# A change to a kernel

A Trainium2 kernel in raw Bass. Each change is traced through the code before it is run; then its result is given, and at the end why.

## The inputs

From the reference program:

~~~python
D_MODEL = 1024
BATCH = 1
SEQ = 512
DEPTH = 1
DEC_BATCH = 1
DEC_SEQ = 512
PAST_LEN = 128
GRID_W = 64
N_MIXERS = 3
EPS = 1e-6
NA_HEADS = 16
NA_HEAD_DIM = D_MODEL // NA_HEADS
NA_MAX_KH = 8
NA_KW = 16
POOL_WINDOWS = (2, 4, 8, 16)
POOL_GROUPS = 4
POOL_GROUP_DIM = D_MODEL // POOL_GROUPS
GLA_HEADS = 4
GLA_DK = D_MODEL // 2
GLA_DV = D_MODEL
GLA_HEAD_K = GLA_DK // GLA_HEADS
GLA_HEAD_V = GLA_DV // GLA_HEADS
GLA_GATE_RANK = 16
GLA_GATE_TAU = 16.0
GLA_CHUNK = 64
GLA_IN_WIDTH = 2 * GLA_DK + 2 * GLA_DV + 2 * GLA_GATE_RANK
N_EXPERTS = 16
EC_CAPACITY = 2
D_EXPERT = 2048
kernel_name = 'hybrid_bidir_encoder_na_pool_gla_ec'
_drawn_inputs = setup_inputs
def setup_inputs(seed: int = 0) -> dict:
    key = jax.random.key(seed)
    ks = jax.random.split(key, 24)
    n_a, n_b, n_c = _mixer_counts()
    nrm = jax.random.normal
    f32 = jnp.float32
    return {
        'x_prompt': nrm(ks[0], (BATCH, SEQ, D_MODEL), f32),
        'x_sample': nrm(ks[1], (DEC_BATCH, DEC_SEQ, D_MODEL), f32),
        'norm_mix_g': 1.0 + 0.02 * nrm(ks[2], (DEPTH, D_MODEL), f32),
        'norm_ffn_g': 1.0 + 0.02 * nrm(ks[3], (DEPTH, D_MODEL), f32),
        'final_norm_g': 1.0 + 0.02 * nrm(ks[4], (D_MODEL,), f32),
        'na_w_qkv': nrm(ks[5], (n_a, D_MODEL, 3 * D_MODEL), f32) * D_MODEL ** -0.5,
        'na_rpb': 0.02 * nrm(ks[6], (n_a, NA_HEADS, 2 * NA_MAX_KH - 1, 2 * NA_KW - 1), f32),
        'na_w_o': nrm(ks[7], (n_a, D_MODEL, D_MODEL), f32) * D_MODEL ** -0.5,
        'pool_w': nrm(ks[8], (n_b, POOL_GROUPS, POOL_GROUP_DIM, POOL_GROUP_DIM), f32) * POOL_GROUP_DIM ** -0.5,
        'pool_scale': 1.0 + 0.02 * nrm(ks[9], (n_b, D_MODEL), f32),
        'gla_w_in': nrm(ks[10], (n_c, D_MODEL, GLA_IN_WIDTH), f32) * D_MODEL ** -0.5,
        'gla_w_gate_f': nrm(ks[11], (n_c, GLA_GATE_RANK, GLA_DK), f32) * GLA_GATE_RANK ** -0.5,
        'gla_b_gate_f': 0.1 * nrm(ks[12], (n_c, GLA_DK), f32),
        'gla_w_gate_b': nrm(ks[13], (n_c, GLA_GATE_RANK, GLA_DK), f32) * GLA_GATE_RANK ** -0.5,
        'gla_b_gate_b': 0.1 * nrm(ks[14], (n_c, GLA_DK), f32),
        'gla_norm_g': 1.0 + 0.02 * nrm(ks[15], (n_c, GLA_DV), f32),
        'gla_w_o': nrm(ks[16], (n_c, GLA_DV, D_MODEL), f32) * GLA_DV ** -0.5,
        'router_w': nrm(ks[17], (DEPTH, D_MODEL, N_EXPERTS), f32) * D_MODEL ** -0.5,
        'moe_w_gate': nrm(ks[18], (DEPTH, N_EXPERTS, D_MODEL, D_EXPERT), f32) * D_MODEL ** -0.5,
        'moe_w_up': nrm(ks[19], (DEPTH, N_EXPERTS, D_MODEL, D_EXPERT), f32) * D_MODEL ** -0.5,
        'moe_w_down': nrm(ks[20], (DEPTH, N_EXPERTS, D_EXPERT, D_MODEL), f32) * D_EXPERT ** -0.5,
    }
def setup_inputs(seed=0):
    import zlib
    import numpy as np
    out = dict(_drawn_inputs(seed))
    spreads = {}
    factors = {'norm_mix_g': 5.91, 'norm_ffn_g': 3.479, 'final_norm_g': 2.87, 'na_rpb': 7.863}
    for name, (base, spread) in spreads.items():
        noise = np.random.default_rng([zlib.crc32(name.encode()), seed]).standard_normal(out[name].shape)
        drawn = base * np.exp(spread * noise) if base else spread * noise
        out[name] = __import__('jax').numpy.asarray(drawn.astype(out[name].dtype))
    for name, factor in factors.items():
        out[name] = (out[name] * factor).astype(out[name].dtype)
    return out
~~~

## The kernel

This version passes the check below. Parts that the changes do not touch are left out, as marked.

~~~python
import numpy as np
import concourse.bass as bass
from concourse import mybir
from contextlib import ExitStack
F32 = mybir.dt.float32
F32R = mybir.dt.float32r
U32 = mybir.dt.uint32
ALU = mybir.AluOpType
ACT = mybir.ActivationFunctionType
AX = mybir.AxisListType
P = 128
D = 1024
T = 512
TRUNKS = 2
GRID_W = 64
ROWS = T // GRID_W
KW = 16
KH = 8
HEADS = 16
HD = D // HEADS
# ... lines 21 to 25 left out
KC = D // P
TILES = T // P
QCOLS = GRID_W // TILES
# ... lines 29 to 34 stand in the diff
RAW_SLOTS = 8
SLOTS = 4
PAIR = 2048
HALF = F // 2
BANK = 512
LINE = 512
# ... lines 41 to 53 stand in the diff
SLOT = {"pre": dict(q=0, k=1), "first": dict(v=2, q=3, k=0), "inner": dict(v=1, w=2, q=3, k=0), "last": dict(v=1, w=2, o=3)}
FRONT_PAIRS = TRUNKS * len(PAIRS)
# ... lines 56 to 62 stand in the diff
    pre, first, inner, last = (sum(k == bank for _, k in STAGES[n]) for n in ("pre", "first", "inner", "last"))
    at = b * (pre + first + (GROUPS - 2) * inner + last)
    if g is None:
        return at
    return at + pre + {"first": 0, "inner": first + (g - 1) * inner, "last": first + (GROUPS - 2) * inner}[stage_name(g)]
def turn(b, g, job):
    jobs = STAGES["pre" if g is None else stage_name(g)]
    at = [n for n, _ in jobs].index(job)
    bank = jobs[at][1]
    return bank, jobs_before(b, g, bank) + sum(k == bank for _, k in jobs[:at])
# ... lines 73 to 76 left out
def encoder_kernel(nc, x, g_mix, g_ffn_col, g_ffn, g_fin, w_qkv, bias, w_o, router_w, w_gate, w_up, w_down, identity, token_numbers, y):
# ... lines 78 to 81 left out
    with ExitStack() as ctx:
        def sb(name, shape, dt=F32):
            return ctx.enter_context(nc.sbuf_tensor(name, shape, dt))
        def sem(name):
            return ctx.enter_context(nc.semaphore(name))
        ident = sb("ident", [P, P])
# ... lines 88 to 98 left out
        nmx = sb("nmx", [P, 2, TILES])
        psum_row = sb("psum_row", [P, 2, TILES])
        rinv = sb("rinv", [P, 2, TILES])
# ... lines 102 to 110 left out
        def sb_line(name, shape, dt=F32):
            return ctx.enter_context(nc.sbuf_tensor(name, shape, dt, align_bytes=LINE))
        with ExitStack() as front:
            ut_high = front.enter_context(nc.sbuf_tensor("ut_high", [P, KC * T], F32R, align_bytes=LINE))
# ... lines 115 to 122 left out
        arena = sb_line("arena", [P, TILES, D])
        early = sb_line("early", [P, TILES * D])
        v = sb_line("v", [P, TILES, GC])
        v_off = sb_line("v_off", [P, TILES - 1, GC])
        bias_sb = sb_line("bias_sb", [P, 2, 3, WIN])
        ot_high = sb_line("ot_high", [P, 2, T], F32R)
# ... lines 129 to 138 stand in the diff
        affw = v_off[0:TRUNKS * E, 0:2, :].rearrange("e a n -> e (a n)")
        xg = xh[:, 0, :]
        raws = [raw[:, j, :] for j in range(SLOTS)] + [raw_more[:, 0, :], raw_more[:, 1, :],
                                                       early[:, 0:PAIR], early[:, PAIR:2 * PAIR]]
# ... lines 143 to 149 left out
        ps = ctx.enter_context(nc.psum_tensor("ps", [P, 8 * BANK], F32))
        def bank(b, n=1):
            return ps[:, b * BANK:(b + n) * BANK]
        const_in = sem("const_in")
        rw_in = sem("rw_in")
        bias_in = [sem(f"bias_in{s}") for s in range(2)]
# ... lines 156 to 158 left out
        full = {k: sem(f"full{k}") for k in (0, 1, 5)}
        free = {k: sem(f"free{k}") for k in (0, 1, 5)}
# ... lines 161 to 167 left out
        h_in = [sem(f"h_in{c}") for c in range(TRUNKS)]
        y_out = sem("y_out")
# ... lines 170 to 176 stand in the diff
        rstd_f = sem("rstd_f")
        ssq_h = sem("ssq_h")
# ... lines 179 to 185 left out
        xt_front = sem("xt_front")
# ... lines 187 to 189 left out
        max_done = sem("max_done")
        nmx_done = sem("nmx_done")
        exp_done = sem("exp_done")
        pt_mm = sem("pt_mm")
# ... lines 194 to 200 stand in the diff
        rt_used = sem("rt_used")
        rw_done = sem("rw_done")
# ... lines 203 to 228 left out
        def pairs_before(e):
            return SLOTS * (body_q(e, 0) - FRONT_Q)
        def wait_full(eng, b, g, job):
            bank, before = turn(b, g, job)
            eng.wait_ge(full[bank], before + 1)
            return bank
        def wait_copied(eng, b, g, job):
            bank, before = turn(b, g, job)
            eng.wait_ge(free[bank], before + 1)
        def head_count(b, g):
            return HEADS * b + GROUP * g
        @block.sync
        def _(sp):
            def load(q, j, src):
                if not (isinstance(q, int) and q == 0):
                    sp.wait_ge(rest_done, SLOTS * (q - 1) + j + 1)
                sp.dma_start(raw[:, j, :].rearrange("p (k n) -> p k n", k=src.shape[1]), src).then_inc(raw_in[j], 16)
# ... lines 246 to 250 left out
            def load_pair(e, i, src):
                sp.wait_ge(rest_done, SLOTS * (body_q(e, i) - RAW_SLOTS // SLOTS) + i % SLOTS + 1)
                r = i % RAW_SLOTS
                sp.dma_start(raws[r].rearrange("p (k n) -> p k n", k=src.shape[1]), src).then_inc(raw_in[r], 16)
            def load_first(i):
                if i < SLOTS:
                    return load(FRONT_Q, i, gate_up_rows(0, 0, i))
                if i < SLOTS + 2:
                    sp.wait_ge(voff_in, 32 * TRUNKS * GROUPS)
# ... lines 260 to 266 stand in the diff
                if n >= FRONT_PAIRS:
                    return load_first(n - FRONT_PAIRS)
                what, g = PAIRS[n % len(PAIRS)]
                if what == "w":
                    src = wo_v[:, 2 * g:2 * g + 2, :]
                else:
# ... lines 273 to 285 stand in the diff
            sp.dma_start(g_col[:, :], g_mix).then_inc(const_in, 16)
            for n in range(SLOTS):
# ... lines 288 to 309 stand in the diff
            with sp.Fori(0, E - 1) as e:
                load_run(e, 0, gate_up_rows, e, 1, GU_PAIRS)
# ... lines 312 to 317 left out
            sp.wait_ge(scattered, 16 * (E - 1))
            sp.wait_ge(u_out, 32 * TRUNKS)
            sp.wait_ge(rest_done, SLOTS * body_q(E - 1, RAW_SLOTS + 1) + 2)
            for c in range(TRUNKS):
                sp.dma_start(h_rows[c][:, :, :], h_dram[c * T:(c + 1) * T, :].rearrange("(i p) d -> p i d", p=P)).then_inc(h_in[c], 16)
            for n, t in enumerate(FIN_VECTOR):
                sp.wait_ge(fin_done, n + 1)
                sp.dma_start(y[t * P:(t + 1) * P, :], h_rows[t // TILES][:, t % TILES, :]).then_inc(y_out, 16)
            sp.wait_ge(y_out, 16 * TRUNKS * TILES)
        @block.gpsimd
        def _(pool):
            def load_grow(g):
                pool.dma_start(grow[:, :], g.broadcast_to([P, D])).then_inc(grow_in, 16)
            def rows_of(buf, dram, b, lo=0, hi=TILES):
                return buf[:, lo:hi, :], dram[b * T + lo * P:b * T + hi * P, :].rearrange("(i p) d -> p i d", p=P)
            pool.wait_ge(xe_in[0][TILES - 1], 16)
# ... lines 334 to 342 stand in the diff
                    pool.dma_start(*rows_of(xh, x, b)).then_inc(xh_in, 16)
# ... lines 344 to 351 stand in the diff
                out, src = rows_of(xh, h_dram, b)
                pool.dma_start(src, out).then_inc(h_out, 16)
                pool.wait_ge(grow_in, 16)
                for i in range(TILES):
                    pool.wait_ge(scaled, TILES * b + i + 1)
                    nc.gpsimd.tensor_tensor(arena[:, i, :], arena[:, i, :], grow[:, :], ALU.mult).then_inc(xs_done, 1)
# ... lines 358 to 381 left out
            for n, t in enumerate(FIN_POOL):
                pool.wait_ge(fin_scaled, n + 1)
                row = h_rows[t // TILES][:, t % TILES, :]
                nc.gpsimd.tensor_tensor(row, row, grow[:, :], ALU.mult).then_inc(fin_pool, 1)
        @block.scalar
        def _(act):
            def high(q, j):
                act.wait_ge(raw_in[j], 16 * (q + 1))
                nc.scalar.copy(w_high[:, j, :], raw[:, j, :]).then_inc(high_done, 1)
# ... lines 391 to 393 left out
                act.wait_ge(var_done, c + 1)
                nc.scalar.activation(sdev[:, TILES * c:TILES * (c + 1)], var[:, TILES * c:TILES * (c + 1)], ACT.Sqrt).then_inc(sdev_done, 1)
# ... lines 396 to 402 stand in the diff
                nc.scalar.copy(pt[:, 512:1024], bank(3)).then_inc(pt_act, 1)
            def copy_v(b, g, part):
                k = wait_full(act, b, g, f"v{part}")
                nc.scalar.copy(v[:, 2 * part:2 * part + 2, :].rearrange("p i n -> p (i n)"), bank(k)).then_inc(free[k], 1)
            def shift_v(b, g):
                wait_copied(act, b, g, "v0")
                wait_copied(act, b, g, "v1")
                act.dma_start(v_off[0:HD, :, :], v[HD:P, 0:TILES - 1, :]).then_inc(voff_in, 16)
# ... lines 411 to 422 stand in the diff
            def x_squares(b, i):
                act.wait_ge(xe_in[b][i], 16)
                if i:
                    act.wait_ge(ssq_xa, 2 * b + 1)
                square(b, early_t, i, arena[:, 0, :], ssq_xa)
            def split_x(b):
                for kc in range(KC):
                    act.wait_ge(xt_front, KC * b + kc + 1)
                    nc.scalar.activation(ut_high[:, kc * T:(kc + 1) * T], bank(NORM_BANKS[kc % 4]), ACT.Copy,
                                         scale=g_col[:, kc:kc + 1]).then_inc(uth_done, 1)
# ... lines 433 to 442 left out
            def copy_h(b, i):
                act.wait_ge(rt_mm, TILES * b + i + 1)
                nc.scalar.copy(rt[i % 2][:, 0:BANK], bank(ROUTER_BANKS[i % 2])).then_inc(rt_act, 1)
            def scale_h(b):
                act.wait_ge(rstd_done, b + 1)
                act.wait_ge(rt_used, TILES * (b + 1))
                for i in range(TILES):
                    at = TILES * (TRUNKS + b) + i
                    nc.scalar.activation(arena[:, i, :], xh[:, i, :], ACT.Copy, scale=rstd[:, at:at + 1]).then_inc(scaled, 1)
            def exp_logits(b):
                act.wait_ge(lg_step, 3 * (b + 1))
                nc.scalar.activation(lg[:, :, :], lg[:, :, :], ACT.Exp).then_inc(lexp_done, 1)
            def group(b, g):
                A = head_count(b, g)
                kind = stage_name(g)
                at = SLOTS * b + g + 1
                exponentials(A, 0)
# ... lines 460 to 487 stand in the diff
            root(0)
            high(0, 0)
# ... lines 490 to 571 left out
            for n, t in enumerate(FIN_POOL):
                c, i = t // TILES, t % TILES
                act.wait_ge(rstd_f, c + 1)
                nc.scalar.activation(h_rows[c][:, i, :], h_rows[c][:, i, :], ACT.Copy,
                                     scale=rstd[:, TILES * (4 + c) + i:TILES * (4 + c) + i + 1]).then_inc(fin_scaled, 1)
# ... lines 577 to 580 left out
        def _(dve):
            def rest(q, j, r=None):
                dve.wait_ge(high_done, SLOTS * q + j + 1)
                nc.vector.tensor_tensor(w_rest[:, j, :], raws[j if r is None else r], w_high[:, j, :].bitcast(F32), ALU.subtract).then_inc(rest_done, 1)
            def one_over_rms(c):
# ... lines 586 to 591 left out
                nc.vector.tensor_scalar(var[:, cols], ssq[:, cols], 1.0 / D, EPS, ALU.mult, ALU.add).then_inc(var_done, 1)
# ... lines 593 to 596 left out
                nc.vector.tensor_tensor(newt[:, 1, cols], newt[:, 0, cols], newt[:, 0, cols], ALU.mult).then_inc(norm_step, 1)
                dve.wait_ge(norm_step, n + 2)
                nc.vector.tensor_tensor(newt[:, 2, cols], newt[:, 1, cols], var[:, cols], ALU.mult).then_inc(norm_step, 1)
                dve.wait_ge(norm_step, n + 3)
                nc.vector.tensor_scalar(newt[:, 1, cols], newt[:, 2, cols], -0.5, 1.5, ALU.mult, ALU.add).then_inc(norm_step, 1)
                dve.wait_ge(norm_step, n + 4)
                done = (rstd_x, rstd_done, rstd_f)[c // TRUNKS]
                nc.vector.tensor_tensor(rstd[:, cols], newt[:, 0, cols], newt[:, 1, cols], ALU.mult).then_inc(done, 1)
                dve.wait_ge(done, c % TRUNKS + 1)
            def normalise(c, dst, src, i, done):
# ... lines 607 to 640 stand in the diff
                    part = xh[:, n // 2, (n % 2) * BANK:(n % 2 + 1) * BANK]
                    nc.vector.tensor_tensor(part, bank(k), part, ALU.add).then_inc(free[k], 1)
            def x_squares(b, i):
# ... lines 644 to 647 left out
                nc.vector.tensor_tensor_reduce(out=arena[:, 2, :], in0=early_t[:, i, :], in1=early_t[:, i, :], scale=1.0,
                                               scalar=0.0, op0=ALU.mult, op1=ALU.add, accum_out=ssq[:, at:at + 1]).then_inc(ssq_xd, 1)
            def x_scale(b):
                for i in range(TILES):
                    nc.vector.tensor_scalar(early_t[:, i, :], early_t[:, i, :], rstd[:, TILES * b + i:TILES * b + i + 1], None,
                                            ALU.mult).then_inc(xe_done, 1)
            def copy_h(b, i):
                dve.wait_ge(rt_mm, TILES * b + i + 1)
                nc.vector.tensor_copy(rt[i % 2][:, BANK:2 * BANK], bank(ROUTER_BANKS[i % 2] + 1)).then_inc(rt_dve, 1)
            def split_x(b):
                for kc in range(KC):
                    dve.wait_ge(uth_done, KC * b + kc + 1)
                    nc.vector.scalar_tensor_tensor(out=ut_rest[:, kc * T:(kc + 1) * T], in0=bank(NORM_BANKS[kc % 4]),
# ... lines 661 to 719 stand in the diff
                    copy_h(b, 1)
                    if b + 1 < TRUNKS:
                        x_squares(b + 1, 1)
                    add_out(b, g, "o", 5, 7)
# ... lines 724 to 841 left out
            for t in range(TRUNKS * TILES):
                row = h_rows[t // TILES][:, t % TILES, :]
# ... lines 844 to 854 left out
        def _(pe):
            def products(terms):
                for part in range(3):
                    for out, lh, lr, rh, rr, start, stop in terms:
                        lhs, rhs = ((lh, rh), (lh, rr), (lr, rh))[part]
                        done = nc.tensor.matmul(out, lhs, rhs, start=start and part == 0, stop=stop and part == 2)
                return done
            def w(j, lo, n):
                return w_high[:, j, lo:lo + n], w_rest[:, j, lo:lo + n]
            def open_job(b, g, job):
                bank_, before = turn(b, g, job)
                if not (isinstance(before, int) and before == 0):
                    pe.wait_ge(free[bank_], before)
                return bank_
            def pair_ready(n):
                pe.wait_ge(rest_done, n + 1)
            def project_t(b, g, job, n):
                k = open_job(b, g, job)
                if job[1] == "0":
                    pair_ready(n)
                m = int(job[1])
                for kc in range(KC):
                    if g is None and job == "q0":
                        pe.wait_ge(utr_done, KC * b + kc + 1)
                    at = slice(kc * T, (kc + 1) * T)
                    last = products([(bank(k), *w(SLOT["pre" if g is None else stage_name(g)][job[0]], kc * GC + m * P, P),
                                      ut_high[:, at], ut_rest[:, at], kc == 0, kc == KC - 1)])
                last.then_inc(full[k], 1)
            def project_v(b, g, part, n):
                k = open_job(b, g, f"v{part}")
                if part == 0:
                    pair_ready(n)
                for i in (2 * part, 2 * part + 1):
                    for kc in range(KC):
                        at = slice(kc * T + i * P, kc * T + (i + 1) * P)
                        last = products([(bank(k)[:, (i % 2) * GC:(i % 2 + 1) * GC], ut_high[:, at], ut_rest[:, at],
                                          *w(SLOT[stage_name(g)]["v"], kc * GC, GC), kc == 0, kc == KC - 1)])
                last.then_inc(full[k], 1)
            def project_out(b, g, what, lo, hi, n):
                if lo == 0:
                    pair_ready(n)
                for t in range(lo, hi):
                    k = open_job(b, g, f"{what}{t}")
                    i, half = t // 2, t % 2
                    for f in range(2):
# ... lines 900 to 994 stand in the diff
                        project_out(b, g, "o", 2 * i + 1, min(2 * i + 3, 2 * TILES), n + 2)
                        logits(b, i - 1)
                        turn_h(b, i)
                    logits(b, TILES - 1)
            def turn_h(b, i):
                wait_copied(pe, b, GROUPS - 1, f"o{2 * i}")
                wait_copied(pe, b, GROUPS - 1, f"o{2 * i + 1}")
# ... lines 1002 to 1015 left out
            def turn_x(b):
                pe.wait_ge(xe_done, TILES * (b + 1))
                for kc in range(KC):
                    if kc >= len(NORM_BANKS):
                        pe.wait_ge(utr_done, KC * b + kc - len(NORM_BANKS) + 1)
                    for i in range(TILES):
                        last = nc.tensor.transpose(bank(NORM_BANKS[kc % 4])[:, i * P:(i + 1) * P], early_t[:, i, kc * P:(kc + 1) * P], ident[:, :])
# ... lines 1023 to 1035 stand in the diff
                with pe.Fori(1, GROUPS - 1) as g:
                    group(b, g)
                group(b, GROUPS - 1)
# ... lines 1039 to 1155 left out
~~~

## The check

Each version is built for the chip and then run in the instruction-level simulator with its race detector on. The run must end, and the outputs must be finite and agree with the reference within bounds. A version can fail by a data race, a semaphore race, a deadlock, NaN or inf, wrong values, a read of memory that it has not written, or a refusal by the build. The simulator fills memory that was never written with NaN and refuses most reads of bytes that still belong to an earlier tile.

## Change 1, to the kernel above

~~~diff
--- before.py
+++ after.py
@@ -29,6 +29,8 @@
 WIN = 2 * P
 WIN_COL = [min(max(QCOLS * i - KW // 2, 0), GRID_W - WIN // ROWS) for i in range(TILES)]
 KIND = [0, 1, 1, 2]
+PAIRED = 2
+HALF_TILES = TILES // 2
 GROUP = 4
 GROUPS = HEADS // GROUP
 GC = GROUP * HD
@@ -41,13 +43,13 @@
 FRONT_Q = TRUNKS * GROUPS
 GU_PAIRS = 8
 D_PAIRS = 4
-OUT_JOBS = [(f"w{n}", b) for n, b in enumerate((0, 1, 5, 0, 1, 5, 0, 1))]
+OUT_JOBS = [(f"w{n}", b) for n, b in enumerate((5, 0, 1, 5, 0, 1, 5, 0))]
+QK_JOBS = [("q0", 5), ("k0", 0), ("q1", 1), ("k1", 5)]
 STAGES = {
-    "pre": [("q0", 0), ("q1", 1), ("k0", 0), ("k1", 1)],
-    "first": [("v0", 5), ("v1", 0), ("q0", 1), ("q1", 5), ("k0", 0), ("k1", 1), ("t0", 5), ("t1", 0)],
-    "inner": [("v0", 1), ("v1", 5), *OUT_JOBS, ("q0", 5), ("q1", 0), ("k0", 1), ("t0", 5), ("t1", 0), ("k1", 1)],
-    "last": [("v0", 1), ("v1", 5), *OUT_JOBS, ("t0", 5), ("t1", 0),
-             *[(f"o{n}", b) for n, b in enumerate((1, 5, 0, 1, 5, 0, 1, 5))]],
+    "pre": QK_JOBS,
+    "first": [("v0", 0), ("v1", 1), *QK_JOBS],
+    "inner": [("v0", 0), ("v1", 1), *OUT_JOBS, *QK_JOBS],
+    "last": [("v0", 0), ("v1", 1), *OUT_JOBS, *[(f"o{n}", b) for n, b in enumerate((1, 5, 0, 1, 5, 0, 1, 0))]],
 }
 PAIRS = [("q", 0), ("k", 0), ("v", 0), ("q", 1), ("k", 1), ("v", 1), ("w", 0), ("q", 2), ("k", 2), ("v", 2), ("w", 1),
          ("q", 3), ("k", 3), ("v", 3), ("w", 2), ("w", 3)]
@@ -56,7 +58,7 @@
 ADD_BANKS = (0, 2, 6)
 ROUTER_BANKS = (2, 6)
 NORM_BANKS = (2, 3, 6, 7)
-K_BANK = 1
+K_BANK = 5
 def stage_name(g):
     return {0: "first", GROUPS - 1: "last"}.get(g, "inner") if isinstance(g, int) else "inner"
 def jobs_before(b, g, bank):
@@ -129,10 +131,10 @@
         ot_rest = sb_line("ot_rest", [P, 2, T], F32R)
         grow = sb_line("grow", [P, D])
         early_t = early[:, :].rearrange("p (i d) -> p i d", i=TILES)
-        qz = early[:, 0:4 * T].rearrange("p (a m t) -> p a m t", a=2, m=2)
-        kt = early[:, 4 * T:6 * T].rearrange("p (m t) -> p m t", m=2)
-        o = early[:, 6 * T:8 * T].rearrange("p (i n) -> p i n", i=TILES)
-        scores = arena[:, 3, :].rearrange("p (i k) -> p i k", i=TILES)
+        qt = early[:, 0:2 * T].rearrange("p (m t) -> p m t", m=2)
+        kt = early[:, 2 * T:4 * T].rearrange("p (m t) -> p m t", m=2)
+        bias_of = (bias_sb, early[:, 4 * T:4 * T + PAIRED * 3 * WIN].rearrange("p (a c k) -> p a c k", a=PAIRED, c=3))
+        scores = [arena[:, r, :].rearrange("p (i k) -> p i k", i=TILES) for r in (3, 0)]
         pt = arena[:, 2, :]
         rt = (v[:, :, :].rearrange("p i n -> p (i n)"), arena[:, 1, :])
         squares_junk = arena[:, 3, :]
@@ -170,7 +172,6 @@
         high_done = sem("high_done")
         rest_done = sem("rest_done")
         pair_used = sem("pair_used")
-        zeros_done = sem("zeros_done")
         ssq_xa, ssq_xd = sem("ssq_xa"), sem("ssq_xd")
         ssq_f = sem("ssq_f")
         rstd_x = sem("rstd_x")
@@ -194,7 +195,8 @@
         pt_act, pt_dve = sem("pt_act"), sem("pt_dve")
         pv_mm = sem("pv_mm")
         rinv_done = sem("rinv_done")
-        o_done = sem("o_done")
+        norm_done = sem("norm_done")
+        ot_done = sem("ot_done")
         oth_done = sem("oth_done")
         rt_mm = sem("rt_mm")
         rt_act, rt_dve = sem("rt_act"), sem("rt_dve")
@@ -260,7 +262,7 @@
                 elif i == SLOTS + 2:
                     sp.wait_ge(s_mm, HEADS * TRUNKS)
                 else:
-                    wait_full(sp, TRUNKS - 1, GROUPS - 1, "t1")
+                    sp.wait_ge(max_done, TILES * HEADS * TRUNKS)
                 src = gate_up_rows(0, 0, i)
                 sp.dma_start(raws[i].rearrange("p (k n) -> p k n", k=src.shape[1]), src).then_inc(raw_in[i], 16)
             def load_nth(n):
@@ -273,13 +275,18 @@
                     c = "qkv".index(what) * D + g * GC
                     src = wqkv_v[:, :, c:c + GC]
                 load(n // SLOTS, n % SLOTS, src)
-            def load_bias(A):
-                if A >= TRUNKS * HEADS:
+            def load_bias(b, g, p):
+                if g == GROUPS:
+                    b, g = b + 1, 0
+                if b >= TRUNKS:
                     return
-                if A >= 2:
-                    sp.wait_ge(max_done, TILES * (A - 1))
-                sp.dma_start(bias_sb[:, A % 2, :, :].rearrange("p a k -> p (a k)"),
-                             bias[(A % HEADS) * P:(A % HEADS + 1) * P, :]).then_inc(bias_in[A % 2], 16)
+                if b or g:
+                    sp.wait_ge(max_done, TILES * (head_count(b, g) - GROUP + PAIRED * (p + 1)))
+                if p and g == 0:
+                    sp.wait_ge(xt_front, KC * (b + 1))
+                h = GROUP * g + PAIRED * p
+                sp.dma_start(bias_of[p].rearrange("p a c k -> p a (c k)"),
+                             bias[h * P:(h + PAIRED) * P, :].rearrange("(a p) k -> p a k", p=P)).then_inc(bias_in[p], 16)
             for i in range(TILES):
                 sp.dma_start(early_t[:, i, :], x[i * P:(i + 1) * P, :]).then_inc(xe_in[0][i], 16)
             sp.dma_start(ident[:, :], identity).then_inc(const_in, 16)
@@ -288,22 +295,28 @@
                 load_nth(n)
             sp.dma_start(gf_col[:, :], g_ffn_col).then_inc(rw_in, 16)
             sp.dma_start(rw[:, :, :], router_w.rearrange("(k p) e -> p k e", p=P)).then_inc(rw_in, 16)
-            load_bias(0)
-            load_bias(1)
-            for n in range(SLOTS, 2 * SLOTS):
+            load_bias(0, 0, 0)
+            load_nth(SLOTS)
+            load_bias(0, 0, 1)
+            for n in range(SLOTS + 1, 2 * SLOTS):
                 load_nth(n)
             for b in range(TRUNKS):
                 n = len(PAIRS) * b + 2 * SLOTS
                 load_nth(n)
                 for g in range(GROUPS):
-                    skip = {0: 2, GROUPS - 1: 3}.get(g)
-                    for hh in range(GROUP):
-                        load_bias(head_count(b, g) + hh + 2)
-                        if hh != skip:
-                            n += 1
-                            load_nth(n)
+                    load_nth(n + 1)
+                    load_bias(b, g + 1, 0)
+                    load_nth(n + 2)
+                    if g + 1 < GROUPS:
+                        load_bias(b, g + 1, 1)
+                    load_nth(n + 3)
+                    n += 3
+                    if stage_name(g) == "inner":
+                        n += 1
+                        load_nth(n)
                 n += 1
                 load_nth(n)
+                load_bias(b, GROUPS, 1)
             def load_run(e, i, rows_of, of, h, count):
                 for jj in range(count):
                     load_pair(e, i + jj, rows_of(of, h, jj))
@@ -334,9 +347,6 @@
             pool.dma_start(*rows_of(xh, x, 0)).then_inc(xh_in, 16)
             load_grow(g_ffn)
             for b in range(TRUNKS):
-                pool.wait_ge(xt_front, KC * (b + 1))
-                nc.gpsimd.memset(qz[HD:P, 0, :, :], 0.0).then_inc(zeros_done, 1)
-                nc.gpsimd.memset(qz[0:HD, 1, :, :], 0.0).then_inc(zeros_done, 1)
                 if b:
                     pool.wait_ge(u_out, 32 * b)
                     pool.wait_ge(h_out, 16 * b)
@@ -344,8 +354,8 @@
                 if b + 1 < TRUNKS:
                     pool.wait_ge(s_mm, HEADS * (b + 1))
                     for i in range(TILES):
-                        if i == TILES - 1:
-                            wait_full(pool, b, GROUPS - 1, "t1")
+                        if i == 2:
+                            pool.wait_ge(max_done, TILES * HEADS * (b + 1))
                         pool.dma_start(early_t[:, i, :], x[(b + 1) * T + i * P:(b + 1) * T + (i + 1) * P, :]).then_inc(xe_in[b + 1][i], 16)
                 for k in full:
                     pool.wait_ge(free[k], jobs_before(b + 1, None, k))
@@ -396,7 +406,7 @@
             def exponentials(A, hh):
                 act.wait_ge(nmx_done, A + hh + 1)
                 for i in range(TILES):
-                    nc.scalar.activation(scores[:, i, :], scores[:, i, :], ACT.Exp, bias=nmx[:, hh % 2, i:i + 1],
+                    nc.scalar.activation(scores[hh % 2][:, i, :], scores[hh % 2][:, i, :], ACT.Exp, bias=nmx[:, hh % 2, i:i + 1],
                                          accum_out=psum_row[:, hh % 2, i:i + 1]).then_inc(exp_done, 1)
             def copy_pt(A, hh):
                 act.wait_ge(pt_mm, A + hh + 1)
@@ -411,12 +421,10 @@
                 act.dma_start(v_off[HD:P, :, :], v[0:HD, 1:TILES, :]).then_inc(voff_in, 16)
             def copy_q(b, g, m):
                 k = wait_full(act, b, g, f"q{m}")
-                nc.scalar.mul(qz[0:HD, 0, m, :], bank(k)[0:HD, :], HD ** -0.5)
-                nc.scalar.mul(qz[HD:P, 1, m, :], bank(k)[HD:P, :], HD ** -0.5).then_inc(free[k], 1)
-            def split_ot(b, g):
-                for f in range(2):
-                    k = wait_full(act, b, g, f"t{f}")
-                    nc.scalar.copy(ot_high[:, f, :], bank(k)).then_inc(oth_done, 1)
+                nc.scalar.mul(qt[:, m, :], bank(k), HD ** -0.5).then_inc(free[k], 1)
+            def split_ot(A, p):
+                act.wait_ge(pv_mm, A + PAIRED * (p + 1))
+                nc.scalar.copy(ot_high[:, p, :], bank(4)).then_inc(oth_done, 1)
             def next_high(b, g, what, last_job, q):
                 wait_full(act, b, g, last_job)
                 high(q, SLOT["pre" if g is None else stage_name(g)][what])
@@ -460,28 +468,43 @@
                 act.wait_ge(full[K_BANK], jobs_before(b, g, K_BANK))
                 high(at, 1 if kind == "first" else 0)
                 copy_v(b, g, 0)
-                copy_pt(A, 0)
                 exponentials(A, 1)
                 copy_v(b, g, 1)
                 shift_v(b, g)
+                copy_pt(A, 0)
                 next_high(b, g, "v", "v1", at)
-                copy_pt(A, 1)
-                exponentials(A, 2)
-                if kind != "first":
+                if kind == "first":
+                    exponentials(A, 2)
+                    copy_q(b, g, 0)
+                    copy_pt(A, 1)
+                    exponentials(A, 3)
+                    split_ot(A, 0)
+                    copy_pt(A, 2)
+                    copy_q(b, g, 1)
+                    copy_pt(A, 3)
+                    next_high(b, g, "q", "q1", at)
+                    split_ot(A, 1)
+                elif kind == "inner":
+                    copy_pt(A, 1)
+                    exponentials(A, 2)
                     next_high(b, g, "w", "w7", at)
-                copy_pt(A, 2)
-                exponentials(A, 3)
-                if kind == "last":
+                    split_ot(A, 0)
+                    exponentials(A, 3)
+                    copy_q(b, g, 0)
+                    copy_pt(A, 2)
                     copy_pt(A, 3)
+                    copy_q(b, g, 1)
+                    split_ot(A, 1)
+                    next_high(b, g, "q", "q1", at)
                 else:
-                    copy_q(b, g, 0)
-                    if kind == "inner":
-                        copy_pt(A, 3)
-                    copy_q(b, g, 1)
-                    next_high(b, g, "q", "q1", at)
-                    if kind == "first":
-                        copy_pt(A, 3)
-                split_ot(b, g)
+                    exponentials(A, 2)
+                    copy_pt(A, 1)
+                    exponentials(A, 3)
+                    split_ot(A, 0)
+                    copy_pt(A, 2)
+                    copy_pt(A, 3)
+                    next_high(b, g, "w", "w7", at)
+                    split_ot(A, 1)
             act.sem_inc(ys_done, 1)
             for i in (0, 2):
                 x_squares(0, i)
@@ -607,34 +630,33 @@
                 nc.vector.scalar_tensor_tensor(out=dst[:, i, :], in0=src[:, i, :], scalar=rstd[:, TILES * c + i:TILES * c + i + 1],
                                                in1=grow[:, :], op0=ALU.mult, op1=ALU.mult).then_inc(done, 1)
             def biased(A, b, g, hh):
+                p, half = hh // 2, hh % 2
                 dve.wait_ge(s_mm, A + hh + 1)
-                dve.wait_ge(bias_in[hh % 2], 16 * (HEADS // 2 * b + GROUP // 2 * g + hh // 2 + 1))
+                dve.wait_ge(bias_in[p], 16 * (GROUPS * b + g + 1))
                 nc.vector.memset(nmx[:, hh % 2, :], 0.0)
                 for i in range(TILES):
-                    nc.vector.tensor_tensor_reduce(out=scores[:, i, :], in0=ps[:, 6 * BANK + i * WIN:6 * BANK + (i + 1) * WIN],
-                                                   in1=bias_sb[:, hh % 2, KIND[i], :], scale=1.0, scalar=-3e38, op0=ALU.add,
+                    a, tile = i // HALF_TILES, HALF_TILES * half + i % HALF_TILES
+                    nc.vector.tensor_tensor_reduce(out=scores[hh % 2][:, i, :], in0=ps[:, 6 * BANK + i * WIN:6 * BANK + (i + 1) * WIN],
+                                                   in1=bias_of[p][:, a, KIND[tile], :], scale=1.0, scalar=-3e38, op0=ALU.add,
                                                    op1=ALU.max, accum_out=mx[:, hh % 2, i:i + 1]).then_inc(max_done, 1)
                 dve.wait_ge(max_done, TILES * (A + hh + 1))
                 nc.vector.tensor_scalar(nmx[:, hh % 2, :], mx[:, hh % 2, :], -1.0, None, ALU.mult).then_inc(nmx_done, 1)
             def copy_pt(A, hh):
                 dve.wait_ge(pt_mm, A + hh + 1)
                 nc.vector.tensor_copy(pt[:, 0:512], bank(2)).then_inc(pt_dve, 1)
-            def output(A, hh):
+            def normalise_rows(A, hh):
                 s = hh % 2
+                dve.wait_ge(exp_done, TILES * (A + hh + 1))
                 nc.vector.reciprocal(rinv[:, s, :], psum_row[:, s, :]).then_inc(rinv_done, 1)
                 dve.wait_ge(rinv_done, A + hh + 1)
-                dve.wait_ge(pv_mm, A + hh + 1)
-                nc.vector.tensor_tensor(o[:, :, hh * HD:(hh + 1) * HD],
-                                        bank(4)[:, 0:TILES * HD].rearrange("p (i n) -> p i n", i=TILES),
-                                        rinv[:, s, :].rearrange("p (i a) -> p i a", a=1).broadcast_to([P, TILES, HD]), ALU.mult).then_inc(o_done, 1)
+                for i in range(TILES):
+                    nc.vector.tensor_scalar(scores[s][:, i, :], scores[s][:, i, :], rinv[:, s, i:i + 1], None, ALU.mult).then_inc(norm_done, 1)
             def copy_k(b, g, m):
                 k = wait_full(dve, b, g, f"k{m}")
                 nc.vector.tensor_copy(kt[:, m, :], bank(k)).then_inc(free[k], 1)
-            def split_ot(b, g):
-                for f in range(2):
-                    k, _ = turn(b, g, f"t{f}")
-                    dve.wait_ge(oth_done, 2 * (GROUPS * b + g) + f + 1)
-                    nc.vector.tensor_tensor(ot_rest[:, f, :], bank(k), ot_high[:, f, :].bitcast(F32), ALU.subtract).then_inc(free[k], 1)
+            def split_ot(b, g, p):
+                dve.wait_ge(oth_done, 2 * (GROUPS * b + g) + p + 1)
+                nc.vector.tensor_tensor(ot_rest[:, p, :], bank(4), ot_high[:, p, :].bitcast(F32), ALU.subtract).then_inc(ot_done, 1)
             def add_out(b, g, what, lo, hi):
                 for n in range(lo, hi):
                     k = wait_full(dve, b, g, f"{what}{n}")
@@ -661,59 +683,69 @@
                                                    scalar=g_col[:, kc:kc + 1], in1=ut_high[:, kc * T:(kc + 1) * T].bitcast(F32),
                                                    op0=ALU.mult, op1=ALU.subtract).then_inc(utr_done, 1)
             def before_groups(b):
+                copy_k(b, None, 0)
                 rest(SLOTS * b + 1, 0)
-                copy_k(b, None, 0)
                 copy_k(b, None, 1)
             def group(b, g):
                 A = head_count(b, g)
                 kind = stage_name(g)
                 at = SLOTS * b + g + 1
                 biased(A, b, g, 0)
+                normalise_rows(A, 0)
                 rest(at, 1 if kind == "first" else 0)
+                biased(A, b, g, 1)
+                normalise_rows(A, 1)
                 copy_pt(A, 0)
-                biased(A, b, g, 1)
                 if kind == "first":
-                    output(A, 0)
+                    biased(A, b, g, 2)
+                    rest(at, SLOT[kind]["v"])
+                    normalise_rows(A, 2)
+                    copy_pt(A, 1)
+                    biased(A, b, g, 3)
+                    normalise_rows(A, 3)
+                    copy_k(b, g, 0)
+                    split_ot(b, g, 0)
+                    copy_pt(A, 2)
+                    copy_pt(A, 3)
+                    rest(at, SLOT[kind]["q"])
+                    copy_k(b, g, 1)
+                    split_ot(b, g, 1)
+                elif kind == "inner":
+                    add_out(b, g, "w", 0, 1)
+                    rest(at, SLOT[kind]["v"])
+                    add_out(b, g, "w", 1, 4)
                     copy_pt(A, 1)
                     biased(A, b, g, 2)
-                    rest(at, SLOT[kind]["v"])
-                    output(A, 1)
+                    add_out(b, g, "w", 4, 6)
+                    normalise_rows(A, 2)
+                    add_out(b, g, "w", 6, 8)
+                    biased(A, b, g, 3)
+                    rest(at, SLOT[kind]["w"])
+                    split_ot(b, g, 0)
+                    normalise_rows(A, 3)
                     copy_pt(A, 2)
-                    biased(A, b, g, 3)
-                    rest(at, SLOT[kind]["q"])
                     copy_k(b, g, 0)
-                    output(A, 2)
                     copy_pt(A, 3)
-                    copy_k(b, g, 1)
-                    output(A, 3)
-                    split_ot(b, g)
-                    return
-                cuts = (0, 4, 8, 8) if kind == "inner" else (0, 2, 5, 8)
-                add_out(b, g, "w", cuts[0], cuts[1])
-                output(A, 0)
-                copy_pt(A, 1)
-                biased(A, b, g, 2)
-                rest(at, SLOT[kind]["v"])
-                add_out(b, g, "w", cuts[1], cuts[2])
-                if kind == "inner":
-                    rest(at, SLOT[kind]["w"])
-                output(A, 1)
-                copy_pt(A, 2)
-                biased(A, b, g, 3)
-                if kind == "last":
-                    add_out(b, g, "w", cuts[2], cuts[3])
-                    rest(at, SLOT[kind]["w"])
-                output(A, 2)
-                copy_pt(A, 3)
-                if kind == "inner":
-                    output(A, 3)
-                    copy_k(b, g, 0)
-                    split_ot(b, g)
+                    split_ot(b, g, 1)
                     rest(at, SLOT[kind]["q"])
                     copy_k(b, g, 1)
                 else:
-                    output(A, 3)
-                    split_ot(b, g)
+                    biased(A, b, g, 2)
+                    add_out(b, g, "w", 0, 1)
+                    rest(at, SLOT[kind]["v"])
+                    add_out(b, g, "w", 1, 2)
+                    normalise_rows(A, 2)
+                    copy_pt(A, 1)
+                    biased(A, b, g, 3)
+                    add_out(b, g, "w", 2, 4)
+                    split_ot(b, g, 0)
+                    normalise_rows(A, 3)
+                    copy_pt(A, 2)
+                    add_out(b, g, "w", 4, 6)
+                    copy_pt(A, 3)
+                    add_out(b, g, "w", 6, 8)
+                    rest(at, SLOT[kind]["w"])
+                    split_ot(b, g, 1)
                     add_out(b, g, "o", 0, 3)
                     copy_h(b, 0)
                     add_out(b, g, "o", 3, 5)
@@ -900,95 +932,107 @@
                         last = products([(bank(k), ot_high[:, f, i * P:(i + 1) * P], ot_rest[:, f, i * P:(i + 1) * P],
                                           *w(SLOT[stage_name(g)][what], f * D + half * BANK, BANK), f == 0, f == 1)])
                     last.then_inc(full[k], 1)
-            def score(A, hh):
-                for i in range(TILES):
-                    lo = WIN_COL[i] * ROWS
-                    last = nc.tensor.matmul(ps[:, 6 * BANK + i * WIN:6 * BANK + (i + 1) * WIN],
-                                            qz[:, hh % 2, hh // 2, i * P:(i + 1) * P], kt[:, hh // 2, lo:lo + WIN], start=True, stop=True)
+            def score(A, b, g, hh):
+                p, half = hh // 2, hh % 2
+                if p == 0:
+                    pe.wait_ge(free[5], jobs_before(b, g, 5) - 1)
+                    pe.wait_ge(free[0], jobs_before(b, g, 0))
+                elif half == 0:
+                    pe.wait_ge(free[1], jobs_before(b, g, 1))
+                    pe.wait_ge(free[5], jobs_before(b, g, 5))
+                if not (isinstance(A, int) and A + hh == 0):
+                    pe.wait_ge(max_done, TILES * (A + hh))
+                for i in range(HALF_TILES):
+                    tile = HALF_TILES * half + i
+                    lo = WIN_COL[tile] * ROWS
+                    for a in range(PAIRED):
+                        at, on = (HALF_TILES * a + i) * WIN, slice(a * HD, (a + 1) * HD)
+                        last = nc.tensor.matmul(ps[:, 6 * BANK + at:6 * BANK + at + WIN], qt[on, p, tile * P:(tile + 1) * P],
+                                                kt[on, p, lo:lo + WIN], start=True, stop=True)
                 last.then_inc(s_mm, 1)
             def turn_probabilities(A, hh):
-                pe.wait_ge(exp_done, TILES * (A + hh + 1))
+                pe.wait_ge(norm_done, TILES * (A + hh + 1))
                 for i in range(TILES):
                     for c in range(2):
                         at = 2 * BANK + i * WIN + c * P
-                        last = nc.tensor.transpose(ps[:, at:at + P], scores[:, i, c * P:(c + 1) * P], ident[:, :])
+                        last = nc.tensor.transpose(ps[:, at:at + P], scores[hh % 2][:, i, c * P:(c + 1) * P], ident[:, :])
                 last.then_inc(pt_mm, 1)
             def values(A, b, g, hh):
+                p, half = hh // 2, hh % 2
                 pe.wait_ge(pt_dve, A + hh + 1)
                 pe.wait_ge(pt_act, A + hh + 1)
-                if not (isinstance(A, int) and A + hh == 0):
-                    pe.wait_ge(o_done, A + hh)
+                if half == 0 and not (isinstance(A, int) and A + hh == 0):
+                    pe.wait_ge(ot_done, 2 * (GROUPS * b + g) + p)
                 if hh == 0:
                     wait_copied(pe, b, g, "v0")
                     wait_copied(pe, b, g, "v1")
                     pe.wait_ge(voff_in, 32 * (GROUPS * b + g + 1))
-                for i in range(TILES):
-                    row = WIN_COL[i] * ROWS
+                for i in range(HALF_TILES):
+                    tile = HALF_TILES * half + i
+                    row = WIN_COL[tile] * ROWS
                     for c in range(2):
-                        vals = (v_off if row % P else v)[:, row // P + c, hh * HD:(hh + 1) * HD]
-                        last = nc.tensor.matmul(bank(4)[:, i * HD:(i + 1) * HD], pt[:, i * WIN + c * P:i * WIN + (c + 1) * P],
-                                                vals, start=c == 0, stop=c == 1)
+                        for a in range(PAIRED):
+                            at, head = (HALF_TILES * a + i) * WIN + c * P, PAIRED * p + a
+                            vals = (v_off if row % P else v)[:, row // P + c, head * HD:(head + 1) * HD]
+                            last = nc.tensor.matmul(bank(4)[a * HD:(a + 1) * HD, tile * P:(tile + 1) * P], vals, pt[:, at:at + P],
+                                                    start=c == 0, stop=c == 1)
                 last.then_inc(pv_mm, 1)
-            def turn_output(A, b, g):
-                pe.wait_ge(o_done, A + GROUP)
-                for f in range(2):
-                    k = open_job(b, g, f"t{f}")
-                    for i in range(TILES):
-                        last = nc.tensor.transpose(bank(k)[:, i * P:(i + 1) * P], o[:, i, f * P:(f + 1) * P], ident[:, :])
-                    last.then_inc(full[k], 1)
             def group(b, g):
                 A = head_count(b, g)
                 kind = stage_name(g)
                 n = len(PAIRS) * b + SLOTS * g + {"first": 2, "inner": 1, "last": 1}[kind]
-                for k in full:
-                    pe.wait_ge(free[k], jobs_before(b, g, k))
-                score(A, 0)
+                score(A, b, g, 0)
                 project_v(b, g, 0, n)
+                score(A, b, g, 1)
+                project_v(b, g, 1, n)
                 turn_probabilities(A, 0)
-                score(A, 1)
-                project_v(b, g, 1, n)
                 if kind == "first":
+                    score(A, b, g, 2)
                     project_t(b, g, "q0", n + 1)
                     values(A, b, g, 0)
                     turn_probabilities(A, 1)
-                    score(A, 2)
-                    project_t(b, g, "q1", n + 1)
+                    score(A, b, g, 3)
+                    project_t(b, g, "k0", n + 2)
                     values(A, b, g, 1)
                     turn_probabilities(A, 2)
-                    score(A, 3)
-                    project_t(b, g, "k0", n + 2)
+                    project_t(b, g, "q1", n + 1)
                     values(A, b, g, 2)
                     turn_probabilities(A, 3)
                     project_t(b, g, "k1", n + 2)
                     values(A, b, g, 3)
-                    turn_output(A, b, g)
-                    return
-                cuts = (0, 4, 8) if kind == "inner" else (0, 2, 5, 8)
-                project_out(b, g, "w", cuts[0], cuts[1], n + 1)
-                values(A, b, g, 0)
-                turn_probabilities(A, 1)
-                score(A, 2)
-                project_out(b, g, "w", cuts[1], cuts[2], n + 1)
-                values(A, b, g, 1)
-                turn_probabilities(A, 2)
-                score(A, 3)
-                if kind == "inner":
+                elif kind == "inner":
+                    pe.wait_ge(ot_done, 2 * (GROUPS * b + g))
+                    project_out(b, g, "w", 0, 4, n + 1)
+                    values(A, b, g, 0)
+                    turn_probabilities(A, 1)
+                    score(A, b, g, 2)
+                    project_out(b, g, "w", 4, 8, n + 1)
+                    values(A, b, g, 1)
+                    score(A, b, g, 3)
                     project_t(b, g, "q0", n + 2)
-                else:
-                    project_out(b, g, "w", cuts[2], cuts[3], n + 1)
-                values(A, b, g, 2)
-                turn_probabilities(A, 3)
-                if kind == "inner":
+                    turn_probabilities(A, 2)
+                    project_t(b, g, "k0", n + 3)
+                    values(A, b, g, 2)
+                    turn_probabilities(A, 3)
                     project_t(b, g, "q1", n + 2)
                     values(A, b, g, 3)
-                    project_t(b, g, "k0", n + 3)
-                    turn_output(A, b, g)
                     project_t(b, g, "k1", n + 3)
                 else:
+                    score(A, b, g, 2)
+                    pe.wait_ge(ot_done, 2 * (GROUPS * b + g))
+                    project_out(b, g, "w", 0, 2, n + 1)
+                    values(A, b, g, 0)
+                    turn_probabilities(A, 1)
+                    score(A, b, g, 3)
+                    project_out(b, g, "w", 2, 4, n + 1)
+                    values(A, b, g, 1)
+                    turn_probabilities(A, 2)
+                    project_out(b, g, "w", 4, 6, n + 1)
+                    values(A, b, g, 2)
+                    turn_probabilities(A, 3)
+                    project_out(b, g, "w", 6, 8, n + 1)
                     values(A, b, g, 3)
-                    turn_output(A, b, g)
-                    wait_copied(pe, b, g, "t0")
-                    wait_copied(pe, b, g, "t1")
+                    pe.wait_ge(ot_done, 2 * (GROUPS * b + g + 1))
                     project_out(b, g, "o", 0, 3, n + 2)
                     turn_h(b, 0)
                     for i in range(1, TILES):
@@ -1023,13 +1067,12 @@
                     last.then_inc(xt_front, 1)
             def before_groups(b):
                 n = len(PAIRS) * b
-                for job, pair in (("q0", n), ("q1", n), ("k0", n + 1), ("k1", n + 1)):
+                for job, pair in (("q0", n), ("k0", n + 1), ("q1", n), ("k1", n + 1)):
                     project_t(b, None, job, pair)
             pe.wait_ge(const_in, 16 * 2)
             turn_x(0)
             before_groups(0)
             for b in range(TRUNKS):
-                pe.wait_ge(zeros_done, 2 * (b + 1))
                 if b:
                     pe.wait_ge(lg_step, 3 * b)
                 group(b, 0)
~~~

### Trace

1. Hunks in order.
 - Constants: `PAIRED = 2`, `HALF_TILES = 2`.
 - `OUT_JOBS`, `QK_JOBS`, `STAGES`: a new order over PSUM banks 0, 1 and 5; the `t` jobs go. `K_BANK` is 5.
 - `early` now holds `qt` (0:1024), `kt` (1024:2048) and bias half 1 (2048:3584). `scores` becomes `arena` rows 3 and 0.
 - Semaphores: `zeros_done` and `o_done` go; `norm_done` and `ot_done` come.
 - SP: `load_first`, `load_bias` and the load order.
 - Pool: the memsets go; the x load waits on `max_done`.
 - ACT: `exponentials`, `copy_q`, `split_ot`, group order.
 - DVE: `biased`, `normalise_rows`, `split_ot`, group order.
 - PE: `score`, `values` into bank 4, no `turn_output`, group order, `before_groups` order.

2. Weight order. Does `rest_done` still count pairs in order? Trunk 0: `rest(1,0)` is pair 4, then in group 0 slots 1, 2, 3 are pairs 5, 6, 7. Group 1 (at=2) takes slots 0, 1, 2, 3, pairs 8 to 11. On SP, n=8 is loaded, group 0 loads 9 to 11, groups 1 and 2 load 12 to 15 and 16 to 19, group 3 loads 20 to 22, and 23 follows; trunk 1 starts at 24. PE at g=1 has n=5: v is pair 5, w 6, q 7, k 8, as `PAIRS` lists them. This closes.

3. `early`. Bias half 1 ends at 2048 + 2*3*256 = 3584, below 4096. Could it overwrite x before the transposes? `sp.wait_ge(xt_front, KC * (b + 1))` gives 8, then 16. For trunk 1 the x loads of tiles 0 and 1 wait for `s_mm` 16, which ends reads of `qt` and `kt`; tiles 2 and 3 wait for `max_done` 64, which ends reads of the bias. `raws[7]` waits for 4*16*2 = 128. These close.

4. Bias contents. The load waits `max_done` at 8 and 16 for group 1, at 24 and 32 for group 2. DVE waits `16 * (GROUPS * b + g + 1)`, one DMA per group per half. It closes.

5. `score`. Contraction runs over partitions 0:64 or 64:128, two row tiles. The Trainium skill's PSUM page says different row tiles may not write one bank at once. `at = (HALF_TILES * a + i) * WIN` is 0 and 256 for a=0 (bank 6), 512 and 768 for a=1 (bank 7). The row tiles have separate banks. Readiness: bank 5's last job is k1 and bank 0's last is k0, so `jobs_before - 1` on bank 5 means q0 was copied; heads 2 and 3 wait for bank 1 (q1) and all of bank 5 (k1). Closed.

6. `values`. Outputs are `bank(4)[a*64:(a+1)*64, tile*128...]`. The groups for a=0 and a=1 are open together in one bank, with starts on each. They lie in quadrants 0-1 and 2-3, and the PSUM page says groups in different quadrants are independent. Each c=0, c=1 pair finishes before the next tile's start. `ot_done` at `2 * (GROUPS * b + g) + p` covers the previous `split_ot` of bank 4. Closed.

7. `scores` and `pt` reuse. `biased(hh)` writes `scores[hh % 2]` after `s_mm`; score hh follows `turn_probabilities(hh - 2)` on PE in all three kinds: first T0, S2, T1, S3; inner T0, T1, S2, S3; last T0, S2, T1, S3. Transposes complete in program order, so this holds. T(hh) also always follows values(hh-1), so `pt` is read before it is refilled. The trunk-1 ordering of `arena` row 0 against the `u` store depends on left-out lines; no verdict rests on it.

8. Group "first", deadlock. PE: S0 v0 S1 v1 T0 S2 q0 V0 T1 S3 k0 V1 T2 q1 V2 T3 k1 V3. DVE reaches `biased` 2 after `copy_pt` 0, `biased` 3 after `copy_pt` 1; ACT reaches exponentials 3 after `copy_pt` 1. T3 needs DVE's rows 3, which need exponentials 3 only. V2 needs `split_ot` 0, which needs V1. No cycle. `qt` and `kt` half 0 are rewritten after S3, since q0 follows S1 and k0 follows S3; half 1 is rewritten by q1 and k1, both after S3.

9. `ot_high` and `ot_rest`. They are single buffers, `[P, 2, T]`. The w job of group g reads the output of group g-1: `ot_high[:, f, i * P:(i + 1) * P]` for f = 0 and 1. Can group g's `split_ot` overwrite them while w still reads? ACT's `split_ot` itself holds only the wait `act.wait_ge(pv_mm, A + PAIRED * (p + 1))`.
 - Inner: PE issues w 0 to 4, V0, T1, S2, w 4 to 8, then V1. `pv_mm` = A+2 comes from V1, after every w. PE matmuls complete in program order, so this closes.
 - Last: PE issues w 0 to 2, V0, T1, S3, w 2 to 4, V1, T2, w 4 to 6, V2, T3, w 6 to 8, V3. Here V1 precedes w4 to w7.

10. The last group in numbers, b=0, g=3, A=12. V1 raises `pv_mm` to 14. ACT, after `exponentials(A, 3)`, runs `split_ot(A, 0)` on that value and writes all of `ot_high[:, 0, :]` with group 3's heads 12 and 13. PE's w4 has i = 4//2 = 2 and f = 0, reading `ot_high[:, 0, 256:384]`, which must still be group 2's. Does any wait put w4 before the write? The write waits for V1, exponentials 3 and earlier ACT work; none needs w4. Does any wait put the write before w4? T2 waits `norm_done` 4*(12+3) = 60, from `normalise_rows(A, 2)`, which DVE runs before its `split_ot(b, g, 0)`. w4's `open_job` waits on bank 0's free for w1, from `add_out(b, g, "w", 1, 2)`, also earlier. w5 is on bank 1 and waits for w2's add, before that split as well. So ACT's write and PE's reads are unordered.

11. DVE repeats it: `split_ot(b, g, 0)` writes `ot_rest[:, 0, :]` after `oth_done`, with w4 and w5 still reading `ot_rest[:, 0, ...]`. Worse for w6 and w7: T3 waits `norm_done` 4*(12+4) = 64, from `normalise_rows(A, 3)`, which follows that split on DVE. So w6 and w7 (tile 3) come after the replacement of half f = 0 and multiply group 3's heads by group 2's weight rows. Those values are wrong on every schedule. Half f = 1 is safe, since `split_ot(A, 1)` waits for V3, after w7.

12. Deadlock in "last". DVE's split 0 needs ACT's split 0, which needs V1 and exponentials 3; `biased` 3 precedes both on DVE. V1 needs w0 to w3: w3 on bank 5 needs only w0's add, done earlier. T3 then needs rows 3, after the split. No cycle, so the run reaches w4.

13. Ranking. The unordered pair on `ot_high[:, 0, :]`, ACT's `split_ot(A, 0)` against PE's w4 and w5 in the last group, is met first and lacks an ordering on any schedule. The wrong operands in w6 and w7 come later. The race detector should stop the run at this pair: a data race, with wrong values behind it.

Verdict before the run: it fails with a data race (chance of passing: 4 in 100).

### Result

The version failed with a data race.

~~~text
RaceCondition: Single-core race (core 0)
WRITE(ot_high) without proper synchronization with prior op READ(ot_high) which is PE instruction #1224, but this WRITE is only synchronized with PE instructions through #1208.
Prior Instruction I-3872 :  PE Matmult out=[dt.float32@ps_set+512:[[4096, 128], [1, 512]]] in=[dt.float32r@w_rest_set+4608:[[8192, 128], [1, 512]], dt.float32r@ot_high_set+256:[[1024, 128], [1, 128]]] start_tensor_calc=False stop_tensor_calc=False tile_size=(128, 128) tile_position=(0, 0) 
Current Instruction I-890 : ACT TensorCopy wait:S[pv_mm]>=14 out=[dt.float32r@ot_high_set:[[1024, 128], [1, 512]]] in=[dt.float32@ps_set+2048:[[4096, 128], [1, 512]]]  update:S[oth_done]++1
~~~

## Trying a fix

Steps 9 to 11 found this fault: ACT's write of `ot_high[:, 0, :]` waits only for `pv_mm` 14 (V1 of the last group), while PE instruction #1224, reading `ot_high` at +256, is w4. A repair must put w4 to w7 before V1.

~~~diff
--- before.py
+++ after.py
@@ -738,11 +738,9 @@
                     copy_pt(A, 1)
                     biased(A, b, g, 3)
-                    add_out(b, g, "w", 2, 4)
+                    add_out(b, g, "w", 2, 8)
                     split_ot(b, g, 0)
                     normalise_rows(A, 3)
                     copy_pt(A, 2)
-                    add_out(b, g, "w", 4, 6)
                     copy_pt(A, 3)
-                    add_out(b, g, "w", 6, 8)
                     rest(at, SLOT[kind]["w"])
                     split_ot(b, g, 1)
@@ -1025,11 +1023,9 @@
                     turn_probabilities(A, 1)
                     score(A, b, g, 3)
-                    project_out(b, g, "w", 2, 4, n + 1)
+                    project_out(b, g, "w", 2, 8, n + 1)
                     values(A, b, g, 1)
                     turn_probabilities(A, 2)
-                    project_out(b, g, "w", 4, 6, n + 1)
                     values(A, b, g, 2)
                     turn_probabilities(A, 3)
-                    project_out(b, g, "w", 6, 8, n + 1)
                     values(A, b, g, 3)
                     pe.wait_ge(ot_done, 2 * (GROUPS * b + g + 1))
~~~

PE now finishes w7 before V1 raises `pv_mm`, so both engines' splits follow all reads of the old halves. The new risk is a deadlock: w7 needs bank 0 back from w4's add, which is why DVE's adds of w2 to w7 move before its split 0; they need only S3 and earlier copies. `o` jobs keep their place. What remains is a hidden second fault, chiefly `arena` row 0 as scores in trunk 1, which rests on left-out lines. Chance of passing: 75 in 100.

The patched version passed the check.

The run confirms the new order in the simulator; the patched version was not run on a chip. It cures the fault, giving up the last group's interleaving of w4 to w7 with V1, T2, V2 and T3.

- "is w4": `ps_set+512` is bank 1, so w5.
- "must put": w4 to w7 before V2, with ACT waiting for w7 before split 0 and DVE's adds placed as in the patch, would serve.
- "w2 to w7 move": w2 and w3 already preceded it.

## Why change 1 failed

The rule is from the message: a write must be ordered after the earlier read. Before the change `split_ot` waited for the `t` jobs of `turn_output`, behind every w job in PE order.

The page "Trainium Architecture — The Big Picture" of the Trainium skill says engines synchronize only through semaphores, so nothing on a chip orders ACT's write and PE's reads of w4 and w5 either; by the code w6 and w7 read replaced data whatever the timing (not run).

The trace in hindsight. The forecast was right. Step 10 decided it: of PE's work the write waits for nothing later than V1, and w4 and w5 come later on PE.

Step 8 is false where it says "`qt` and `kt` half 0 are rewritten after S3". In the first group q0 stands between S2 and S3, and nothing holds `copy_q(b, g, 0)` for S3. The real guard for `qt` is S1, as scores 2 and 3 read half 1; `kt` half 0 does follow S3.

The second fault, w6 and w7 in step 11, recounts correctly and is absent from the patched version, where both come before V1. Step 7 left `arena` row 0 to left-out lines; the patched version keeps that layout and passed, so the simulator raised nothing there.

To carry over. When a change moves the producer of a single-buffered operand earlier, list for each group kind the PE jobs that still read the old contents, and check that the producer's write is ordered after the last of them.
